# Gated-sigmoid kernel: Tile-scheduled body and edited closing block replaced by a hand-synchronised program with its own buffers, semaphores and shutdown

A Trainium2 kernel in Tile, reviewed for correctness before it was run.

## The reference

~~~python
import numpy as np
def setup_inputs():
    return {
        "x": np.random.randn(8192, 8192).astype(np.float32),
    }
def reference(x: np.ndarray) -> np.ndarray:
    a, b = np.split(x, 2, axis=-1)
    return a * (1 / (1 + np.exp(-b)))
import numpy as _np_drawn
_drawn = setup_inputs
def setup_inputs():
    _np_drawn.random.seed(32211537)
    return _drawn()
~~~

## The kernel before

This version passed the check below.

~~~python
from contextlib import ExitStack
import concourse.bass as bass
import concourse.tile as tile
from concourse import mybir
from concourse._compat import with_exitstack
def _tiles(ctx, tc, x, out):
    nc = tc.nc
    P = nc.NUM_PARTITIONS
    fp32 = mybir.dt.float32
    SIG = mybir.ActivationFunctionType.Sigmoid
    n_rows, n_cols = x.shape
    half = n_cols // 2
    R = 2
    SLOTS = 2
    n_tiles = n_rows // (P * R)
    x_t = x.rearrange("(n p r) m -> n p (r m)", p=P, r=R)
    out_t = out.rearrange("(n p r) m -> n p (r m)", p=P, r=R)
    pool = ctx.enter_context(tc.tile_pool(name="io", bufs=1))
    xs = [pool.tile([P, R * n_cols], fp32, name=f"x_sb{k}") for k in range(SLOTS)]
    os = [pool.tile([P, R * half], fp32, name=f"o_sb{k}") for k in range(SLOTS)]
    whole = [(0, 8)]
    fourths = [(0, 2), (2, 4), (4, 6), (6, 8)]
    loads = [whole] * n_tiles
    works = [whole] * n_tiles
    stores = [whole] * n_tiles
    behind = [0] * n_tiles
    works[0] = works[-1] = stores[-1] = fourths
    behind[-1] = 1
    def meet(a, b):
        return a[0] < b[1] and b[0] < a[1]
    traced = [[] for _ in range(SLOTS)]
    load_of, mul_of, store_of = {}, {}, {}
    def place(i, ins, *needs):
        kept = {n.ins.name for n in needs}
        for e in traced[i % SLOTS]:
            if e.ins.name not in kept:
                tc.declare_no_dep(ins.ins, e.ins, reason="follows from the waits that are kept")
        traced[i % SLOTS].append(ins)
        tc.keep_in_program_order(ins)
        return ins
    def load(i):
        for lo, hi in loads[i]:
            c = slice(lo * n_cols // 4, hi * n_cols // 4)
            ins = nc.sync.dma_start(out=xs[i % SLOTS][:, c], in_=x_t[i, :, c])
            free = [m for w, m in mul_of.get(i - SLOTS, []) if meet(w, (lo, hi))]
            load_of.setdefault(i, []).append(((lo, hi), place(i, ins, *free)))
    def store(i, lo, hi):
        c = slice(lo * half // 4, hi * half // 4)
        ins = nc.scalar.dma_start(out=out_t[i, :, c], in_=os[i % SLOTS][:, c])
        done = [m for w, m in mul_of[i] if meet(w, (lo, hi))]
        store_of.setdefault(i, []).append(((lo, hi), place(i, ins, *done)))
    def work(i, lo, hi):
        rows = xs[i % SLOTS].rearrange("p (r h m) -> p r h m", r=R, h=2)
        packed = os[i % SLOTS].rearrange("p (r m) -> p r m", r=R)
        if hi - lo == 4 * R:
            r, c = slice(0, R), slice(0, half)
        else:
            r = slice(lo // 4, lo // 4 + 1)
            c = slice(lo % 4 * half // 4, (lo % 4 + hi - lo) * half // 4)
        b = rows[:, r, 1, c]
        landed = [s for w, s in load_of[i] if meet(w, (lo, hi))]
        sig = place(i, nc.scalar.activation(out=b, in_=b, func=SIG), *landed)
        mul = nc.vector.tensor_mul(out=packed[:, r, c], in0=rows[:, r, 0, c], in1=b)
        gone = [s for w, s in store_of.get(i - SLOTS, []) if meet(w, (lo, hi))]
        mul_of.setdefault(i, []).append(((lo, hi), place(i, mul, sig, *gone)))
    for i in range(SLOTS):
        load(i)
    for i in range(n_tiles):
        due = list(stores[i])
        for k, (lo, hi) in enumerate(works[i]):
            work(i, lo, hi)
            ready = works[i][k - behind[i]][1] if k >= behind[i] else 0
            while k < len(works[i]) - 1 and due and due[0][1] <= ready:
                store(i, *due.pop(0))
        if i + SLOTS < n_tiles:
            load(i + SLOTS)
        for lo, hi in due:
            store(i, lo, hi)
def _launch_early(nc):
    SP = mybir.EngineType.SP
    entry, body = (b.instructions for b in nc.main_func.blocks[:2])
    load = next(i for i in body if i.engine == SP and i.opcode == "DMACopy")
    assert not load.sync_info.on_wait
    body.remove(load)
    where = next(k for k, i in enumerate(entry) if i.engine == SP and i.opcode == "Drain")
    entry.insert(where, load)
def _close_on_sync(nc):
    SP, POOL = mybir.EngineType.SP, mybir.EngineType.Pool
    ACT = mybir.EngineType.Activation
    block = nc.main_func.blocks[2].instructions
    waits = block[0]
    assert waits.engine == SP and waits.opcode == "Drain" and len(waits.sync_info.on_wait) > 1
    pool = [i for i in block if i.engine == POOL]
    drain1, gather1, release1, reset, clear, drain2, gather2, release2 = pool
    assert reset.is_reset_sema and clear.opcode == "ISA"
    others = [i for i in block[1:] if i.engine != POOL]
    arrive = [i for i in others[: len(others) // 2] if i.opcode == "Drain"]
    assert len(arrive) == 4
    body = nc.main_func.blocks[1].instructions
    last = [i for i in body if i.engine == ACT and i.opcode == "DMACopy"][-1].sync_info.on_update[0].id
    final = [w for w in waits.sync_info.on_wait if w.id == last]
    assert len(final) == 1
    def event(engine, wait, update=()):
        return mybir.InstEventSemaphore(
            name=nc.get_next_instruction_name(),
            engine=engine,
            debug=waits.debug,
            sync_info=mybir.SyncInfo(on_wait=[wait], on_update=list(update)),
        )
    n = len(block)
    for lo, hi in ((reset.reset_range_start, last), (last + 1, reset.reset_range_stop)):
        if lo < hi:
            nc.gpsimd.sem_clear(range(lo, hi))
    clears = block[n:]
    assert clears and all(i.opcode == "ISA" for i in clears)
    back = mybir.SyncUpdate(
        sync_type="semaphore",
        id=last,
        ant_name=final[0].ant_name,
        update_mode="sem-sub-imm",
        update_value=final[0].wait_value,
        update_reg=None,
    )
    block[:] = [
        *arrive,
        drain1,
        gather1,
        *(event(POOL, w) for w in waits.sync_info.on_wait if w.id != last),
        reset,
        *clears,
        drain2,
        event(SP, final[0], [back]),
    ]
@with_exitstack
def kernel_body(
    ctx: ExitStack,
    tc: tile.TileContext,
    x: bass.AP,
    out: bass.AP,
):
    nc = tc.nc
    with ExitStack() as pools:
        _tiles(pools, tc, x, out)
    tc.close()
    tc.compile()
    _launch_early(nc)
    _close_on_sync(nc)
_INS = ['x']
_OUTS = [((8192, 4096), 'float32')]
def kernel(**inputs):
    import numpy as _np
    import concourse.bacc as _bacc
    import concourse.tile as _tile
    from concourse import mybir as _mybir
    from concourse.bass_utils import run_bass_kernel_spmd as _run
    nc = _bacc.Bacc("TRN2", target_bir_lowering=False, num_devices=1)
    arrays, args = {}, []
    for name in _INS:
        a = _np.ascontiguousarray(inputs[name])
        if a.dtype.kind in "iu":
            a = a.astype(_np.int64)
        arrays[f"in_{name}_dram"] = a
        args.append(nc.dram_tensor(f"in_{name}_dram", a.shape, _mybir.dt.from_np(a.dtype), kind="ExternalInput").ap())
    for i, (shape, dtype) in enumerate(_OUTS):
        dt = _mybir.dt.from_np(_np.dtype(dtype))
        args.append(nc.dram_tensor(f"out_{i}_dram", shape, dt, kind="ExternalOutput").ap())
    with _tile.TileContext(nc) as tc:
        kernel_body(tc, *args)
    r = _run(nc, [arrays], core_ids=[0])
    got = tuple(r.results[0][f"out_{i}_dram"] for i in range(len(_OUTS)))
    return got[0]
~~~

## The change

The kernel computes a * sigmoid(b) over 32 row tiles with two buffer slots. The Tile scheduler now sees only the first load, which is moved ahead of the entry barrier, so the framework's drain, barriers and clears run while that load is in flight. Everything else is emitted afterwards as plain engine code. Each ordered instruction carries one wait, because `ready` counts both a tile's first sigmoid and the release of its output slot. A short close clears the semaphores on GpSimd while SyncE waits only for the last stores.

~~~diff
--- before.py
+++ after.py
@@ -2,150 +2,119 @@
 import concourse.bass as bass
 import concourse.tile as tile
 from concourse import mybir
 from concourse._compat import with_exitstack
-def _tiles(ctx, tc, x, out):
-    nc = tc.nc
-    P = nc.NUM_PARTITIONS
-    fp32 = mybir.dt.float32
-    SIG = mybir.ActivationFunctionType.Sigmoid
-    n_rows, n_cols = x.shape
-    half = n_cols // 2
-    R = 2
-    SLOTS = 2
-    n_tiles = n_rows // (P * R)
-    x_t = x.rearrange("(n p r) m -> n p (r m)", p=P, r=R)
-    out_t = out.rearrange("(n p r) m -> n p (r m)", p=P, r=R)
-    pool = ctx.enter_context(tc.tile_pool(name="io", bufs=1))
-    xs = [pool.tile([P, R * n_cols], fp32, name=f"x_sb{k}") for k in range(SLOTS)]
-    os = [pool.tile([P, R * half], fp32, name=f"o_sb{k}") for k in range(SLOTS)]
-    whole = [(0, 8)]
-    fourths = [(0, 2), (2, 4), (4, 6), (6, 8)]
-    loads = [whole] * n_tiles
-    works = [whole] * n_tiles
-    stores = [whole] * n_tiles
-    behind = [0] * n_tiles
-    works[0] = works[-1] = stores[-1] = fourths
-    behind[-1] = 1
-    def meet(a, b):
-        return a[0] < b[1] and b[0] < a[1]
-    traced = [[] for _ in range(SLOTS)]
-    load_of, mul_of, store_of = {}, {}, {}
-    def place(i, ins, *needs):
-        kept = {n.ins.name for n in needs}
-        for e in traced[i % SLOTS]:
-            if e.ins.name not in kept:
-                tc.declare_no_dep(ins.ins, e.ins, reason="follows from the waits that are kept")
-        traced[i % SLOTS].append(ins)
-        tc.keep_in_program_order(ins)
+P = 128
+R = 2
+SLOTS = 2
+class _Program:
+    def __init__(self, nc, x, out):
+        self.nc = nc
+        fp32 = mybir.dt.float32
+        n_rows, n_cols = x.shape
+        self.half = n_cols // 2
+        self.n_tiles = n_rows // (P * R)
+        self.x = x.rearrange("(n p r) m -> n p (r m)", p=P, r=R)
+        self.out = out.rearrange("(n p r) m -> n p (r m)", p=P, r=R)
+        self.xs = [nc.alloc_sbuf_tensor(f"x_sb{s}", [P, R * n_cols], fp32).ap() for s in range(SLOTS)]
+        self.os = [nc.alloc_sbuf_tensor(f"o_sb{s}", [P, R * self.half], fp32).ap() for s in range(SLOTS)]
+        self.loaded = [nc.alloc_semaphore(f"loaded{s}") for s in range(SLOTS)]
+        self.ready = [nc.alloc_semaphore(f"ready{s}") for s in range(SLOTS)]
+        self.product = nc.alloc_semaphore("product")
+        self.sigmoid = nc.alloc_semaphore("sigmoid")
+        self.arrived = nc.alloc_semaphore("arrived")
+        self.last = nc.alloc_semaphore("last")
+        self.to_ready = [0] * SLOTS
+        self.products = self.sigmoids = self.lasts = 0
+        self.done = {}
+    def load(self, i, after=None):
+        s = i % SLOTS
+        ins = self.nc.sync.dma_start(out=self.xs[s][:, :], in_=self.x[i]).then_inc(self.loaded[s], 16)
+        if i >= SLOTS:
+            ins._wait_ge(self.product, self.done[i - SLOTS])
         return ins
-    def load(i):
-        for lo, hi in loads[i]:
-            c = slice(lo * n_cols // 4, hi * n_cols // 4)
-            ins = nc.sync.dma_start(out=xs[i % SLOTS][:, c], in_=x_t[i, :, c])
-            free = [m for w, m in mul_of.get(i - SLOTS, []) if meet(w, (lo, hi))]
-            load_of.setdefault(i, []).append(((lo, hi), place(i, ins, *free)))
-    def store(i, lo, hi):
-        c = slice(lo * half // 4, hi * half // 4)
-        ins = nc.scalar.dma_start(out=out_t[i, :, c], in_=os[i % SLOTS][:, c])
-        done = [m for w, m in mul_of[i] if meet(w, (lo, hi))]
-        store_of.setdefault(i, []).append(((lo, hi), place(i, ins, *done)))
-    def work(i, lo, hi):
-        rows = xs[i % SLOTS].rearrange("p (r h m) -> p r h m", r=R, h=2)
-        packed = os[i % SLOTS].rearrange("p (r m) -> p r m", r=R)
-        if hi - lo == 4 * R:
-            r, c = slice(0, R), slice(0, half)
+    def work(self, i, pieces):
+        nc, s = self.nc, i % SLOTS
+        rows = self.xs[s].rearrange("p (r h m) -> p r h m", r=R, h=2)
+        packed = self.os[s].rearrange("p (r m) -> p r m", r=R)
+        waits = []
+        for k, (r, c) in enumerate(pieces):
+            b = rows[:, r, 1, c]
+            sig = nc.scalar.activation(out=b, in_=b, func=mybir.ActivationFunctionType.Sigmoid)
+            if k == 0:
+                sig._wait_ge(self.loaded[s], 16 * (i // SLOTS + 1))
+                self.to_ready[s] += 1 + (16 if i >= SLOTS else 0)
+                waits.append((self.ready[s], self.to_ready[s]))
+                sig.then_inc(self.ready[s], 1)
+            else:
+                self.sigmoids += 1
+                waits.append((self.sigmoid, self.sigmoids))
+                sig.then_inc(self.sigmoid, 1)
+        for (r, c), wait in zip(pieces, waits):
+            mul = nc.vector.tensor_mul(out=packed[:, r, c], in0=rows[:, r, 0, c], in1=rows[:, r, 1, c])
+            mul._wait_ge(*wait)
+            mul.then_inc(self.product, 1)
+            self.products += 1
+        self.done[i] = self.products
+    def store(self, i, lo=0, hi=None, products=None):
+        s, final = i % SLOTS, i == self.n_tiles - 1
+        hi = R * self.half if hi is None else hi
+        queue = self.nc.sync if final else self.nc.scalar
+        ins = queue.dma_start(out=self.out[i][:, lo:hi], in_=self.os[s][:, lo:hi])
+        ins._wait_ge(self.product, self.done[i] if products is None else products)
+        if final:
+            self.lasts += 16
+            ins.then_inc(self.last, 16)
         else:
-            r = slice(lo // 4, lo // 4 + 1)
-            c = slice(lo % 4 * half // 4, (lo % 4 + hi - lo) * half // 4)
-        b = rows[:, r, 1, c]
-        landed = [s for w, s in load_of[i] if meet(w, (lo, hi))]
-        sig = place(i, nc.scalar.activation(out=b, in_=b, func=SIG), *landed)
-        mul = nc.vector.tensor_mul(out=packed[:, r, c], in0=rows[:, r, 0, c], in1=b)
-        gone = [s for w, s in store_of.get(i - SLOTS, []) if meet(w, (lo, hi))]
-        mul_of.setdefault(i, []).append(((lo, hi), place(i, mul, sig, *gone)))
-    for i in range(SLOTS):
-        load(i)
-    for i in range(n_tiles):
-        due = list(stores[i])
-        for k, (lo, hi) in enumerate(works[i]):
-            work(i, lo, hi)
-            ready = works[i][k - behind[i]][1] if k >= behind[i] else 0
-            while k < len(works[i]) - 1 and due and due[0][1] <= ready:
-                store(i, *due.pop(0))
-        if i + SLOTS < n_tiles:
-            load(i + SLOTS)
-        for lo, hi in due:
-            store(i, lo, hi)
+            ins.then_inc(self.ready[s], 16)
+        return ins
+    def trace(self):
+        n, half = self.n_tiles, self.half
+        whole = [(slice(0, R), slice(0, half))]
+        fourths = [(slice(r, r + 1), slice(h * half // 2, (h + 1) * half // 2)) for r in range(R) for h in range(2)]
+        self.load(1)
+        for i in range(n):
+            self.work(i, fourths if i in (0, n - 1) else whole)
+            if i + SLOTS < n:
+                self.load(i + SLOTS)
+            if i < n - 1:
+                self.store(i)
+        for k in range(4):
+            self.store(n - 1, k * half // 2, (k + 1) * half // 2, self.products - 3 + k)
+    def close(self):
+        nc, s = self.nc, (self.n_tiles - 2) % SLOTS
+        for engine in (nc.scalar, nc.vector, nc.sync):
+            engine.drain().then_inc(self.arrived, 1)
+        nc.gpsimd.wait_ge(self.arrived, 3)
+        nc.gpsimd.wait_ge(self.ready[s], self.to_ready[s] + 16)
+        ids = sorted(h.num for h in (*self.loaded, *self.ready, self.product, self.sigmoid, self.arrived))
+        assert ids == list(range(ids[0], ids[-1] + 1)) and self.last.num not in ids
+        nc.gpsimd.sem_clear(range(ids[0], ids[-1] + 1))
+        nc.gpsimd.drain()
+        nc.sync.wait_ge(self.last, self.lasts).then_inc(self.last, -self.lasts)
 def _launch_early(nc):
     SP = mybir.EngineType.SP
     entry, body = (b.instructions for b in nc.main_func.blocks[:2])
     load = next(i for i in body if i.engine == SP and i.opcode == "DMACopy")
     assert not load.sync_info.on_wait
     body.remove(load)
     where = next(k for k, i in enumerate(entry) if i.engine == SP and i.opcode == "Drain")
     entry.insert(where, load)
-def _close_on_sync(nc):
-    SP, POOL = mybir.EngineType.SP, mybir.EngineType.Pool
-    ACT = mybir.EngineType.Activation
-    block = nc.main_func.blocks[2].instructions
-    waits = block[0]
-    assert waits.engine == SP and waits.opcode == "Drain" and len(waits.sync_info.on_wait) > 1
-    pool = [i for i in block if i.engine == POOL]
-    drain1, gather1, release1, reset, clear, drain2, gather2, release2 = pool
-    assert reset.is_reset_sema and clear.opcode == "ISA"
-    others = [i for i in block[1:] if i.engine != POOL]
-    arrive = [i for i in others[: len(others) // 2] if i.opcode == "Drain"]
-    assert len(arrive) == 4
-    body = nc.main_func.blocks[1].instructions
-    last = [i for i in body if i.engine == ACT and i.opcode == "DMACopy"][-1].sync_info.on_update[0].id
-    final = [w for w in waits.sync_info.on_wait if w.id == last]
-    assert len(final) == 1
-    def event(engine, wait, update=()):
-        return mybir.InstEventSemaphore(
-            name=nc.get_next_instruction_name(),
-            engine=engine,
-            debug=waits.debug,
-            sync_info=mybir.SyncInfo(on_wait=[wait], on_update=list(update)),
-        )
-    n = len(block)
-    for lo, hi in ((reset.reset_range_start, last), (last + 1, reset.reset_range_stop)):
-        if lo < hi:
-            nc.gpsimd.sem_clear(range(lo, hi))
-    clears = block[n:]
-    assert clears and all(i.opcode == "ISA" for i in clears)
-    back = mybir.SyncUpdate(
-        sync_type="semaphore",
-        id=last,
-        ant_name=final[0].ant_name,
-        update_mode="sem-sub-imm",
-        update_value=final[0].wait_value,
-        update_reg=None,
-    )
-    block[:] = [
-        *arrive,
-        drain1,
-        gather1,
-        *(event(POOL, w) for w in waits.sync_info.on_wait if w.id != last),
-        reset,
-        *clears,
-        drain2,
-        event(SP, final[0], [back]),
-    ]
 @with_exitstack
 def kernel_body(
     ctx: ExitStack,
     tc: tile.TileContext,
     x: bass.AP,
     out: bass.AP,
 ):
     nc = tc.nc
-    with ExitStack() as pools:
-        _tiles(pools, tc, x, out)
+    prog = _Program(nc, x, out)
+    tc.info.no_tile_sem_insts.add(prog.load(0).ins.name)
     tc.close()
     tc.compile()
     _launch_early(nc)
-    _close_on_sync(nc)
+    prog.trace()
+    prog.close()
 _INS = ['x']
 _OUTS = [((8192, 4096), 'float32')]
 def kernel(**inputs):
     import numpy as _np
~~~

## The check

The check is the build for the chip, then a run in the instruction-level simulator with its race detector on. The run must end, and the outputs must be finite and agree with the reference within bounds. The ways it can end:

A. it passes
B. a data race: two accesses to the same memory (SBUF, PSUM or DRAM) that nothing orders, a PSUM bank conflict among them
C. a semaphore race: a wait that different increments can meet, or an increment or clear that is not ordered with a wait and can change what the wait sees
D. deadlock or hang: instructions wait on each other for ever, whether the build finds the cycle, the simulator stops, or the run times out
E. NaN or inf turns up in an output or on the way
F. wrong values: finite, but they differ from the reference by more than the check allows
G. a read of memory that was never written or still holds another tile's data, or an access out of bounds
H. the build refuses the kernel: no space, an operand or instruction that the hardware rules do not allow, or a check of the builder such as low-precision accumulation
I. the chip stops the program with an error

## The review, before the run

Sizes: `n_tiles` = 8192/256 = 32. SBUF holds 2×64 KiB + 2×32 KiB = 192 KiB per partition, under the roughly 208 KiB usable, and no Tile pool competes.

**`loaded[s]`.** Sixteen loads per slot add 16 each, to 256. The first sigmoid of tile i waits for `16 * (i // SLOTS + 1)`. Load i+2 waits for `done[i]` products, which follow that sigmoid, so only one load per slot is ever in flight. No wait can be met by another load's partial count.

**`ready[s]`, the shared counter.** It takes +1 from a sigmoid and +16 from a store.
- Tile 0 waits for 1.
- Tile 2 waits for 18 = 1 + 16 (store 0) + 1 (sigmoid 2). The two new increments are unordered with each other, but 18 needs both.
- The next increments, store 2 and sigmoid 4, both follow product `done[2]`, hence mul 2, so nothing can arrive early.
- Tiles 30 and 31 wait for 1 + 15·17 = 256. GpSimd waits for 272 after store 30.

The Trainium skill's DMA page advises a dedicated semaphore, zero at first DMA use, with waits in multiples of 16. This counter departs from that advice, but the arithmetic leaves no ambiguous wait.

**`product` and `sigmoid`.** Each has one incrementing engine, in order. `done` runs 4, 5, … 34, 38. The last stores wait for 35, 36, 37 and 38, matching the four quarter products. Flat offsets r·4096 + h·2048 equal k·2048, so the store slices match the mul slices. `sigmoid` reaches 6, and the waits are 1–3 and 4–6.

**Buffer reuse.**
- `xs`: load i+2 waits on the last mul of tile i, which follows its sigmoids and its load.
- `os`: the first mul of tile i waits for store i-2 through `ready`. Later quarters follow it on VectorE.
- Later sigmoid quarters follow the first one's load wait on ScalarE.
- Sigmoids run in place on quarters disjoint from those the muls are reading.

**Deadlock.** ScalarE issues all of a tile's sigmoids before the store that waits on its products. SyncE issues load i+2 on products of tile i only. The trace advances from tile 0 to tile 31 with no cycle.

**Early load.** It carries its own `then_inc` and is exempted by `no_tile_sem_insts`. Tile's closing clear would hurt only if its range covered `loaded0`. That semaphore is allocated separately, and the old reset was a contiguous range containing Tile's own semaphores. The old code also appended `sem_clear` to block 2 after `tc.compile()`, so late emission lands after Tile's final barrier. The closing Drain still carried several waits at that point, which suggests later lowering, activation table loads included, runs afterwards.

**Close.** ScalarE, VectorE and SyncE drain into `arrived`, and GpSimd waits for 3. Every wait on a cleared semaphore precedes one of those drains or is GpSimd's own. Store 29 was awaited by tile 31 and store 30 by the 272 wait. The four last stores total 64 on `last`, which is outside the cleared range.

**Least trusted.** `then_inc(self.last, -self.lasts)` depends on the builder accepting a negative increment, where the old code wrote `sem-sub-imm`. The mixed `ready` counter under the race detector comes next. The wait and the subtraction keep their old order, and every `ready` threshold needs all outstanding increments.

Shapes, dtype and numerics are unchanged: fp32 throughout, every byte loaded before it is read, and all output covered.

Chances: A 68%, B 3%, C 11%, D 4%, E 1%, F 2%, G 2%, H 8%, I 1%.

Forecast: A.

## The result

The version passed the check. It also gave the right result on a Trainium2 chip.

## Which parts matter

Each of these was run through the same check:

- the change without its part at lines 87 to 133 (from `def _close_on_sync(nc):`) of the kernel before: passed the check

## Why

The program passes because each wait on a DMA or shared counter needs all increments that can be outstanding when it is tested, each wait on `product` or `sigmoid` counts one engine's increments in order, and every buffer reuse follows one of those waits.

**`ready[s]`.** This counter mixes +1 from a sigmoid with +16 from a store. The line `self.to_ready[s] += 1 + (16 if i >= SLOTS else 0)` gives 1 for tile 0 and 18 for tile 2. Before tile 2's first product, only store 0 and tile 2's first sigmoid can add to the 1 already there. Reaching 18 therefore needs both in full, in either order.

Store 2 waits for `done[2]`. Sigmoid 4 waits for load 4, which waits for the same count, so neither can add early. After fifteen further tiles the slot stands at 1 + 15·17 = 256.

Had the 16 been omitted, tile 2 would have waited for 2. Part of store 0's completion could then meet that wait before the sigmoid finished or `os` was free. The Trainium skill's DMA page explains that a hardware-generated DMA may raise its semaphore part of the way at once, and that only the full 16 means the data landed. That slip was not run.

**Input slots.** `ins._wait_ge(self.product, self.done[i - SLOTS])` orders load i after the last product of tile i-2. That product follows the tile's sigmoids, and its first sigmoid follows the earlier load. One load per slot is in flight, so `16 * (i // SLOTS + 1)` can be met only by completed loads.

**Split tiles.** Tiles 0 and 31 have four products each. The other thirty have one, so `product` ends at 38. The last stores wait for 35 to 38, and store k covers columns k·2048 to (k+1)·2048, which product k writes. A start of `self.products - 4 + k` would have let each store read a quarter not yet written (not run).

**The close.** ScalarE, VectorE and SyncE each raise `arrived` after their own waits on the semaphores to be cleared. Store 30 needs more, because its completion arrives by semaphore. `nc.gpsimd.wait_ge(self.ready[s], self.to_ready[s] + 16)` waits for 272 on slot 0. Without it, store 30's increments could arrive after the clear (not run).

Slot 1 owes nothing further: tile 31's first product already waited for store 29, and store 31 signals `last`. That semaphore stays outside the clear, as `self.last.num not in ids` asserts. SyncE waits for 64 on it and subtracts 64.

**The early load.** It signals `loaded[0]` through its own `then_inc` and has no wait, which `assert not load.sync_info.on_wait` checks. The pass shows that the build's assertions held, including the one on consecutive semaphore numbers.

**Left open.** The run with the removal of `_close_on_sync` left out also passed. The new `kernel_body` never calls that function, so this shows only that its deletion is harmless. It says nothing about the new close. No run isolates the negative increment, the 272 wait or the exemption through `no_tile_sem_insts`. What Tile itself clears, and where the late instructions stand relative to its final barrier, is not printed. The pass shows that the whole works, not which details could be dropped.

## On a chip

A simulator pass leaves open the real timing of the early load against the entry and closing sections, and whether the semaphores are back at zero for another launch. The chip gave the right result; repeated launches are not shown. This rests on the code, and on the DMA page's rule that a DMA semaphore must be zero at first use.

## The review in hindsight

The forecast was right. The deciding step was the count of `ready`: "The two new increments are unordered with each other, but 18 needs both." It then showed that the next increments follow `done[2]`, which closes the risk of an early wake-up rather than just noting a shared semaphore.

The close was treated with the same care: store 30 through 272, slot 1 through tile 31's own wait, and `last` outside the cleared range.

The weaker step was the early load. "That semaphore is allocated separately" does not by itself show that Tile's closing clear misses it, and "late emission lands after Tile's final barrier" was inferred from the old code's appends to block 2. Nothing printed gives the new reset range. The result agrees with both statements without proving either. Naming the negative increment as least trusted was fair, since no printed line shows how the builder lowers it.

## What to carry to other kernels

When one semaphore collects increments from several producers, list every increment that can be outstanding at each wait and check that the threshold needs all of them, then that the next increments depend on that wait. When a kernel replaces a framework's shutdown with its own, match each DMA issued to a wait for its full count before its semaphore is cleared. For a DMA issued on SyncE or ScalarE, a drain on the issuing engine should not be counted as that wait.
